# A change to a kernel

A Trainium2 kernel in raw Bass. Each change is traced through the code before it is run; then its result is given, and at the end why.

## The inputs

From the reference program:

~~~python
D_MODEL = 1024
BATCH = 1
SEQ = 512
DEPTH = 2
GRID_W = 64
CTX_LEN = 256
N_BRANCH = 3
MIX_W = 512
HEAD_DIM = 64
N_HEADS = MIX_W // HEAD_DIM
CONV_WIDTH = 3
D_DECAY_LORA = 64
D_AAA_LORA = 64
D_GATE_LORA = 128
NA_ROWS = 8
NA_COLS = 16
D_FF = -(-(8 * D_MODEL) // (3 * 256)) * 256
ROPE_THETA = 10000.0
EPS = 1e-6
LN_X_EPS = 64e-5
NEG_INF = -1e30
C_CONV = 3 * MIX_W
C_RWKV = 3 * MIX_W + D_DECAY_LORA + D_AAA_LORA
C_ATTN = 3 * MIX_W
C_GATE = N_BRANCH * D_MODEL
D_IN = C_CONV + C_RWKV + D_GATE_LORA + C_ATTN + C_GATE
IN_SPLITS = [C_CONV, C_CONV + C_RWKV, C_CONV + C_RWKV + D_GATE_LORA, C_CONV + C_RWKV + D_GATE_LORA + C_ATTN]
RWKV_SPLITS = [MIX_W, 2 * MIX_W, 3 * MIX_W, 3 * MIX_W + D_DECAY_LORA]
kernel_name = 'hybrid_conv_rwkv7_natten_dit'
_drawn_inputs = setup_inputs
def setup_inputs(seed: int = 0) -> dict:
    key = jax.random.key(seed)
    ks = jax.random.split(key, 26)
    f32 = jnp.float32
    def nrm(k, shape, s):
        return s * jax.random.normal(k, shape, f32)
    return {
        'x': nrm(ks[0], (BATCH, SEQ, D_MODEL), 1.0),
        'c': nrm(ks[1], (BATCH, D_MODEL), 1.0),
        'ctx': nrm(ks[2], (BATCH, CTX_LEN, D_MODEL), 1.0),
        'c_ctx': nrm(ks[3], (D_MODEL,), 1.0),
        'w_ada': nrm(ks[4], (DEPTH, D_MODEL, 6 * D_MODEL), D_MODEL ** -0.5),
        'b_ada': nrm(ks[5], (DEPTH, 6 * D_MODEL), 0.01),
        'norm_g': 1.0 + nrm(ks[6], (DEPTH, 4, D_MODEL), 0.05),
        'w_in': nrm(ks[7], (DEPTH, D_MODEL, D_IN), D_MODEL ** -0.5),
        'conv_w': nrm(ks[8], (DEPTH, CONV_WIDTH, MIX_W), CONV_WIDTH ** -0.5),
        'rwkv_mu': jax.random.uniform(ks[9], (DEPTH, 2, C_RWKV), f32, 0.0, 1.0),
        'rwkv_w0': jax.random.uniform(ks[10], (DEPTH, 2, MIX_W), f32, -6.0, 0.0),
        'rwkv_w2': nrm(ks[11], (DEPTH, 2, D_DECAY_LORA, MIX_W), 0.1 * D_DECAY_LORA ** -0.5),
        'rwkv_a0': nrm(ks[12], (DEPTH, 2, MIX_W), 0.1),
        'rwkv_a2': nrm(ks[13], (DEPTH, 2, D_AAA_LORA, MIX_W), 0.5 * D_AAA_LORA ** -0.5),
        'rwkv_kk': 0.85 + nrm(ks[14], (DEPTH, MIX_W), 0.05),
        'rwkv_ka': 1.0 + nrm(ks[15], (DEPTH, MIX_W), 0.05),
        'rwkv_rk': nrm(ks[16], (DEPTH, N_HEADS, HEAD_DIM), 0.1),
        'rwkv_g2': nrm(ks[17], (DEPTH, D_GATE_LORA, MIX_W), D_GATE_LORA ** -0.5),
        'lnx_g': 1.0 + nrm(ks[18], (DEPTH, MIX_W), 0.05),
        'lnx_b': nrm(ks[19], (DEPTH, MIX_W), 0.01),
        'na_rpb': nrm(ks[20], (DEPTH, N_HEADS, 2 * NA_ROWS - 1, 2 * NA_COLS - 1), 0.1),
        'w_up': nrm(ks[21], (DEPTH, N_BRANCH, MIX_W, D_MODEL), MIX_W ** -0.5),
        'w_o': nrm(ks[22], (DEPTH, D_MODEL, D_MODEL), D_MODEL ** -0.5),
        'w_ffn_in': nrm(ks[23], (DEPTH, D_MODEL, 2 * D_FF), D_MODEL ** -0.5),
        'w_ffn_out': nrm(ks[24], (DEPTH, D_FF, D_MODEL), D_FF ** -0.5),
    }
def setup_inputs(seed=0):
    import zlib
    import numpy as np
    out = dict(_drawn_inputs(seed))
    spreads = {}
    factors = {'rwkv_w2': 8.0, 'rwkv_a0': 5.367, 'lnx_g': 6.225, 'lnx_b': 46.086, 'na_rpb': 24.054}
    for name, (base, spread) in spreads.items():
        noise = np.random.default_rng([zlib.crc32(name.encode()), seed]).standard_normal(out[name].shape)
        drawn = base * np.exp(spread * noise) if base else spread * noise
        out[name] = __import__('jax').numpy.asarray(drawn.astype(out[name].dtype))
    for name, factor in factors.items():
        out[name] = (out[name] * factor).astype(out[name].dtype)
    return out
~~~

## The kernel

This version passes the check below. Parts that the changes do not touch are left out, as marked.

~~~python
import math
from contextlib import ExitStack
import numpy as np
import concourse.bass as bass
from concourse import mybir
D, SEQ, CTX, DEPTH, MIX, HD, FF = 1024, 512, 256, 2, 512, 64, 2816
P = 128
T = CTX + SEQ
GW, GR = 64, SEQ // 64
NROW, NCOL = 8, 16
KD, KM, NJ = D // P, MIX // P, FF // P
HP = MIX // P
# ... lines 13 to 66 left out
    def __init__(self, sem, passes=1, per=1, primed=0):
        self.sem, self.passes, self.per, self.primed = sem, passes, per, primed
        self.total = primed + passes * per
    def ready(self, use, i, k=1):
        return i * self.per + (use * self.total + self.primed + k)
    def free(self, use, i, k=1):
        return i * self.per + (use * self.total + k)
def program(nc, a, debug=None):
    F = mybir.dt.float32
    R = mybir.dt.float32r
# ... lines 77 to 80 left out
    with ctx:
        def sb(name, n):
            return ctx.enter_context(nc.sbuf_tensor(name, [P, n], F))
        def sem(name):
            return ctx.enter_context(nc.semaphore(name))
# ... lines 86 to 96 left out
        def both(name, n):
            with nc.sbuf_tensor(name, [P, n], F) as whole:
                pass
            return whole, ctx.enter_context(nc.sbuf_tensor(name + "_rounded", [P, n], R))
        resid, resid_r = both("resid", KD * T)
        hx, hx_r = both("hx", KD * T)
        slots, slots_r = zip(*[both(f"slot{s}", 8 * P) for s in range(4)])
        NA_ = 9216 + 25984
        with nc.sbuf_tensor("arena", [P, NA_], F) as arena:
            pass
        with nc.sbuf_tensor("branches_low", [P, 3 * HP * T], R) as br_lo, nc.sbuf_tensor("branches_high", [P, 3 * HP * T], R) as br_hi:
            pass
        win_hi = ctx.enter_context(nc.sbuf_tensor("branch_weights_high", [P, 3 * 8 * P], R))
        sb("arena_low", NJ * T - 3 * 8 * P)
        hx_hi, hx_lo, w_parts = [ctx.enter_context(nc.sbuf_tensor(name, [P, n], R))
# ... lines 112 to 144 left out
        slab_used = [sem(f"slab_used_{s}") for s in range(4)]
# ... lines 146 to 160 left out
        lora_high = sem("lora_weights_rounded")
# ... lines 162 to 164 left out
        segs_of = lambda l, all_tokens=False: [0, 1] if (l == 0 or all_tokens) else [1]
# ... lines 166 to 172 left out
        def phase_barrier(e, name):
            phase_arrive(e, name)
# ... lines 175 to 181 stand in the diff
            STREAM.append(((l, "ffn_in"), NJ // 2, (1, 1, 1, 1)))
            STREAM.append(((l, "ffn_out"), 2, (1, 5, 5, 0)))
        before, sofar = {}, [0] * 4
        for key, passes, uses in STREAM:
# ... lines 186 to 190 left out
        def wait_slab(pe, l, phase, s, i, k=0):
            pe.wait_ge(slab_full[s], nth(l, phase, s, i, k) * 16 + 16)
        def block(s, j):
            return slots[s][:, j * P:(j + 1) * P]
        def products(outs, blocks, rhs, segs, done_before=None):
# ... lines 196 to 209 left out
        WIN_HI = [win_hi[:, s * 8 * P:(s + 1) * 8 * P] for s in range(3)]
        slab_split = [sem(f"slab_split_{s}") for s in range(2)]
        def hx_product(out, high, low, k, s):
            c0, c1 = SEGS[s]
            w = slice(k * P, (k + 1) * P)
            return split_products(out, high[:, w], low[:, w], MIX_HI[:, k, c0:c1], MIX_LO[:, k, c0:c1], k == 0, k == KD - 1)
        def hx_products(outs, slot, segs, done_before=None):
            for s in segs:
                for k in range(KD):
                    first, last = hx_product(outs[s], WIN_HI[slot], slots_r[slot], k, s)
                    if done_before is not None:
                        first.then_inc(done_before, 1)
                        done_before = None
            return last
        def pair(i, width=(CTX, SEQ)):
            return [bank[i][:, 0:width[0]], bank[i + 1][:, 0:width[1]]]
        def sync_program(sp):
            def load(l, phase, s, i, k, src, cols=8 * P):
                sp.wait_ge(slab_used[s], nth(l, phase, s, i, k) + 1)
# ... lines 229 to 244 stand in the diff
                stage_sp(sp, l, PRO, -1, 0)
                for hp in range(HP - 1):
                    stage_sp(sp, l, BODY, hp, hp + 1)
                stage_sp(sp, l, TAIL, HP - 1, HP)
                tile_load(sp, l, NRW + 3)
# ... lines 250 to 297 left out
            return last
        def add_bias(l, j, n, ps):
            return nc.vector.tensor_tensor(MOD[l][:, bass.ds(j, n), :], ps.rearrange("p (j s) -> p j s", s=2),
                                           bada[:, bass.ds(j + l * NADA, n)].unsqueeze(2).to_broadcast([P, n, 2]), ALU.add)
        ROWS0 = arena[:, NJ * T:NJ * T + 4 * P]
        ADA_SLAB = [hx[:, j * 8 * P:(j + 1) * 8 * P] for j in range(6)] + [arena[:, (2 + j) * 8 * P:(3 + j) * 8 * P] for j in range(10)]
        STATS_AFTER = {0: (0, 1), 1: (2,), 2: (3, 4), 3: (5,), 4: (6, 7)}
        def opening_pe(pe):
            pe.wait_ge(silu_done, 1)
            def rows(j):
                pe.wait_ge(ada_full[j], 16)
                ada_rows(ADA_SLAB[j], bank[2 * (j // 4 % 2)][:, j % 4 * P:(j % 4 + 1) * P])
# ... lines 310 to 357 left out
        def square(act, use, k, src, dst, reuse=True):
# ... lines 359 to 377 left out
        def stats_pe(pe, use, segs, tiles=range(KD)):
# ... lines 379 to 401 left out
        def rest_dve(dve, use, half, k, lo):
# ... lines 403 to 407 left out
            nc.vector.tensor_tensor(rest[:, k, lo:T], WHOLE[half][k % 4][:, lo:T], high[:, k, lo:T], ALU.subtract).then_inc(norm_rest.sem, 1)
# ... lines 409 to 428 left out
        def norm_act(act, use, half, segs):
            for k in range(KD):
# ... lines 431 to 437 left out
                if k % 2 == 0:
                    for s in segs:
# ... lines 440 to 445 stand in the diff
        def add_dve(dve, use, half, segs, Y):
            lo = SEGS[segs[0]][0]
# ... lines 448 to 456 left out
        ZSEG = [(1, 1 + CTX), (2 + CTX, 2 + T)]
        def conv_step(dve, l, i, j):
            def tile(k, s):
                return CT[:, k, SEGS[s][0]:SEGS[s][1]]
# ... lines 461 to 494 left out
        ZR = [rw(T + 3) for _ in range(3)]
        WIDE_AT = rw.at
        wide = rw(10 * W1)
        TMP = [wide[:, i * W1:(i + 1) * W1] for i in range(8)]
# ... lines 499 to 523 left out
        PRO, BODY, TAIL, ATT = "pro", "body", "tail", "attention"
        TILES_IN = {PRO: 11, BODY: 9, TAIL: 6, ATT: 4}
        FIRST_TILE = {(PRO, -1): 0}
# ... lines 527 to 530 left out
        NT = len(TILES)
        NRW = FIRST_TILE[ATT, 0]
# ... lines 533 to 544 left out
        def tile_bank(l, g, s):
            if len(tile_segs(l, g)) == 2:
                return s
            return 1 - sum(len(tile_segs(l, y)) == 1 for y in range(g)) % 2
        def tile_out(l, g, s):
            return bank[6 + tile_bank(l, g, s)][:, 0:SEGS[s][1] - SEGS[s][0]]
# ... lines 551 to 553 left out
        def seg_count(l, g, s):
            return sum(s in tile_segs(x, y) for x in range(l + 1) for y in range(NT if x < l else g + 1))
# ... lines 556 to 582 left out
        rw_tables = sem("rwkv_tables_loaded")
        lora_prod = sem("lora_products")
        lora_copy = sem("lora_copied")
        lora_mix = sem("lora_mixed")
        lora_act = sem("lora_activated")
        w_high = Count(sem("mix_weights_rounded"), NT)
        w_low = Count(sem("mix_weight_rests"), NT)
        seg_prod = [sem(f"tile_products_{s}") for s in range(2)]
        seg_taken = [sem(f"tile_taken_{s}") for s in range(2)]
        spilled = [Count(sem(f"tile_in_dram_{b}"), (spill_no(NRW - 1) + 3 - b) // 3, 16) for b in range(3)]
        att_spilled = [Count(sem(f"attention_tile_in_dram_{b}"), (NT - NRW) // 2, 16) for b in range(2)]
# ... lines 594 to 612 left out
        def weights_high(g):
            return WIN_HI[g % 3] if g < NRW + 3 else WIN_ATT[g % 2]
        class Banks:
            def __init__(self, pe):
                self.pe, self.busy, self.slot_before = pe, [None, None], None
            def free(self, s):
                if self.busy[s] is not None:
                    self.pe.wait_ge(*self.busy[s])
        def tile_steps(pe, l, g, segs, banks_of, mark, rows_due):
            slot = g % 3
            for s in segs:
                for k in range(KD):
                    if k == 0:
                        pe.wait_ge(w_low.sem, w_low.ready(l, g))
                        banks_of.free(tile_bank(l, g, s))
                    first, last = hx_product(tile_out(l, g, s), weights_high(g), slots_r[slot], k, s)
                    if banks_of.slot_before is not None:
                        first.then_inc(slab_used[banks_of.slot_before], 1)
                        banks_of.slot_before = None
                    if k == KD - 1:
                        last.then_inc(seg_prod[s], 1)
# ... lines 634 to 651 left out
        def tile_load(sp, l, g):
            s = g % 3
            sp.wait_ge(slab_used[s], nth(l, "rwkv", s, 0, g // 3) + 1)
            sp.dma_start(slots[s][:, :], a["w_mix"][l, g]).then_inc(slab_full[s], 16)
        def rows_load(sp, c):
            if c < 2:
                sp.wait_ge(slab_used[3], nth(0, "rwkv", 3, 0, 0) + 1)
# ... lines 659 to 661 left out
        def tile_round(act, l, g):
            wait_slab(act, l, "rwkv", g % 3, 0, g // 3)
            nc.scalar.activation(weights_high(g), slots[g % 3][:, :], ACT.Copy).then_inc(w_high.sem, 1)
        def tile_rest(pool, l, g):
            pool.wait_ge(w_high.sem, w_high.ready(l, g))
            for half in (slice(0, 4 * P), slice(4 * P, 8 * P)):
                last = nc.gpsimd.tensor_tensor(slots_r[g % 3][:, half], slots[g % 3][:, half], weights_high(g)[:, half], ALU.subtract)
            last.then_inc(w_low.sem, 1)
# ... lines 670 to 692 stand in the diff
            for s in range(2):
                nc.scalar.activation(ZL[:, ZSEG[s][0]:ZSEG[s][1]], pair(0)[s], ACT.Copy)
            act.drain().then_inc(lora_copy, 1)
# ... lines 696 to 701 stand in the diff
            last.then_inc(lora_act, 1)
        def lora_dve(dve, l):
            for z in [ZL] + ZR:
# ... lines 705 to 727 left out
        def stage_pe(pe, l, st, hp, hq):
            stage = 0 if st == PRO else hp + 1
            at_bank = Banks(pe)
            g0 = FIRST_TILE[st, hp]
            where = [0]
            def mark(name):
                gap_of[l, st, hp, name] = where[0]
            outs = [1, 0] if l == 0 else [1]
            both_done = 2 // len(outs)
            def small(name, s, lhs, rhs, done, taken_by, count=1):
                at_bank.free(s)
                nc.tensor.matmul(pair(6)[s], lhs, rhs, start=True, stop=True).then_inc(done.sem, count)
# ... lines 740 to 742 left out
            def tile(t, part=None):
                g = g0 + t
                segs = [s for s in tile_order(g) if s in tile_segs(l, g) and part in (None, s)]
                def rows_due(k):
                    for c in rows_of(l, g)[(k == 6):(k == 6) + 1] if k in (3, 6) else []:
                        rows_pe(pe, c, at_bank)
                        mark(("rows", c))
                        yield 0.5
                yield from tile_steps(pe, l, g, segs, at_bank, mark, rows_due)
# ... lines 752 to 757 stand in the diff
                    r = slice(64 * x, 64 * x + 64)
                    for s in (1, 0):
# ... lines 760 to 771 left out
            def gate_of_readout():
                for s in outs:
                    yield small("gt", s, SMALL[:, 2 * P:3 * P], SG[:, SEGS[s][0]:SEGS[s][1]], post_pe, (post_act.sem, post_act.ready(l, hp, 2 - s)), both_done)
                nc.tensor.drain().then_inc(small_free.sem, 1)
            def sum_of_readout(j):
                for s in outs:
                    if s == 1:
                        pe.wait_ge(*((post_dve.sem, post_dve.ready(l, hp, 1)) if j == 0 else (post_act.sem, post_act.ready(l, hp, 3))))
                    yield small(("sum", j), s, SAME, TMP[2 * j][:, SEGS[s][0]:SEGS[s][1]], post_pe,
# ... lines 781 to 791 stand in the diff
                    yield from decay_and_rate(1)
                    nc.tensor.drain().then_inc(small_free.sem, 1)
# ... lines 794 to 837 left out
            def weight(t0, t1):
                return sum(KD * sum(COST[s] for s in tile_segs(l, g0 + t)) + 0.5 * len(rows_of(l, g0 + t)) for t in range(t0, t1))
            out_cost = sum(COST[s] for s in outs)
# ... lines 841 to 847 stand in the diff
                spans = [weight(0, 5) / 5] * 5 + [weight(5, 6) + read]
            def fill(b, i, parts):
                where[0] = GAPS * b + i
                filler.upto(sum(spans[:b]) + spans[b] * parts)
# ... lines 852 to 860 left out
            nc.tensor.drain().then_inc(slab_used[at_bank.slot_before], 1)
            for s in range(2):
                at_bank.free(s)
        def blocks_of(st):
            return [st != PRO] * 5 + [st != TAIL]
        def stage_act(act, l, st, hp, hq):
            g0, nt = FIRST_TILE[st, hp], TILES_IN[st]
            at = lambda name: gap_of[l, st, hp, name]
            outs = [1, 0] if l == 0 else [1]
            both_done, lo = 2 // len(outs), SEGS[outs[-1]][0]
            def rounding():
                for g in range(g0 + 2, g0 + nt + 2):
# ... lines 873 to 879 stand in the diff
                    for s in segs:
                        yield at((g, s))
# ... lines 882 to 885 left out
                        act.wait_ge(seg_prod[s], seg_count(l, g, s))
                        dst = ZR[i][:, ZSEG[s][0]:ZSEG[s][1]] if kind == "head" else SPILL[b][:, SEGS[s][0]:SEGS[s][1]]
                        nc.scalar.activation(dst, tile_out(l, g, s), ACT.Copy).then_inc(seg_taken[s], 1)
                    if kind != "head":
                        yield at((g, segs[-1])) + 1
                        act.wait_ge(seg_taken[segs[-1]], seg_count(l, g, segs[-1]))
# ... lines 892 to 927 left out
            def readout():
                yield at("gt")
                act.wait_ge(made.sem, made.ready(l, hq if st == BODY else hp, 8))
                for s in outs:
                    act.wait_ge(post_pe.sem, post_pe.ready(l, hp, 2 - s))
                    nc.scalar.activation(TMP[4][:, SEGS[s][0]:SEGS[s][1]], pair(6)[s], ACT.Copy).then_inc(post_act.sem, both_done)
# ... lines 934 to 938 left out
                for s in outs:
                    act.wait_ge(post_pe.sem, post_pe.ready(l, hp, 6 - s))
                    nc.scalar.activation(TMP[3][:, SEGS[s][0]:SEGS[s][1]], pair(6)[s], ACT.Ln, scale=1.0 / HD, bias=one[:, 1:2]).then_inc(post_act.sem, both_done)
# ... lines 942 to 955 left out
        def stage_dve(dve, l, st, hp, hq):
            g0 = FIRST_TILE[st, hp]
            at = lambda name: gap_of[l, st, hp, name]
            outs = [1, 0] if l == 0 else [1]
            both_done, lo, tlo = 2 // len(outs), SEGS[outs[-1]][0], TSEG[outs[-1]][0]
            def rows():
                for g in range(g0, g0 + TILES_IN[st]):
                    for c in rows_of(l, g):
                        yield at(("rows", c))
# ... lines 965 to 971 stand in the diff
                    elif st == BODY:
                        dve.wait_ge(stored[o].sem, stored[o].ready(l, hp, 64))
                def mix(o, d, out):
                    off = -1 if d == 0 else 1
                    if d == 0:
                        s, g_o = min(tile_segs(l, g0 + HEAD_TILE[o])), g0 + HEAD_TILE[o]
                        dve.wait_ge(seg_taken[s], seg_count(l, g_o, s))
                    c = tlo if o == 0 else 0
                    nc.vector.tensor_tensor(out[:, c:], ZR[HEAD_TILE[o]][:, 1 + off + c:1 + off + W1], ZR[HEAD_TILE[o]][:, 1 + c:1 + W1], ALU.subtract)
                    dve.drain()
                def mixed(o, d, out):
                    c = tlo if o == 0 else 0
                    return nc.vector.scalar_tensor_tensor(out=out[:, c:], in0=out[:, c:], scalar=mu(d, o), in1=ZR[HEAD_TILE[o]][:, 1 + c:1 + W1], op0=ALU.mult, op1=ALU.add)
                for d in range(2):
                    k = 8 * d
                    g = max(g + 1, at((g0, 0)) + 1)
# ... lines 988 to 1013 stand in the diff
                    yield g
                    dve.wait_ge(pre_act.sem, pre_act.ready(l, hq, k + 2))
                    for (t0, t1), (c0, c1) in zip(TSEG, SEGS):
# ... lines 1017 to 1051 stand in the diff
                    dve.drain()
                    if d == 0:
                        g = max(g + 1, at((g0 + 2, 0)) + 1)
# ... lines 1055 to 1068 stand in the diff
                    nc.vector.tensor_tensor(TMP[1], TMP[1], E2, ALU.mult).then_inc(made.sem, 1)
                    assert g < at(("bonus", d))
                    g = at(("bonus", d))
                    yield g
                    for s in outs:
                        (c0, c1), (t0, t1) = SEGS[s], TSEG[s]
# ... lines 1075 to 1094 stand in the diff
                ready = hq if st == BODY else hp
                yield 5 * GAPS - 1
# ... lines 1097 to 1102 left out
                for s in outs:
# ... lines 1104 to 1133 left out
        def stage_sp(sp, l, st, hp, hq):
# ... lines 1135 to 1148 left out
            def stage_load(h, n):
# ... lines 1150 to 1153 left out
                for j in range(2):
                    if st != PRO or n:
# ... lines 1156 to 1158 left out
            def next_load(t):
                for c in rows_of(l, g0 + t):
                    if c + 2 < NROWS:
                        rows_load(sp, c + 2)
# ... lines 1163 to 1170 stand in the diff
                    rows_load(sp, 1)
                for t in range(11):
# ... lines 1173 to 1338 left out
        def block_act(act, l, hp, n, between, after_readout, read):
# ... lines 1340 to 1344 left out
            for j in range(2):
# ... lines 1346 to 1350 left out
                nc.scalar.activation(UU[j][:, 4:6].rearrange("p x h t -> p (x h t)"), C[j][:, 2 * P:4 * P], ACT.Copy).then_inc(blk_act[j].sem, 1)
            between(0)
            for j in range(2):
                on_pe(j, 3)
                nc.scalar.activation(WR[j][:, :, 1, :], C[j][:, 0:P].rearrange("p (h j) -> p h j", h=2), ACT.Copy).then_inc(blk_act[j].sem, 1)
            for i in range(1, 11):
                between(i)
            for j in range(2):
                on_pe(j, 14)
                zq = A[j][:, 0:4 * HD].rearrange("p (h o j) -> p h o j", h=2, o=2)
                nc.scalar.activation(ZZ[j], zq[:, :, 0, :], ACT.Copy).then_inc(blk_act[j].sem, 1)
# ... lines 1362 to 1381 left out
        def block_dve(dve, l, hp, n, between):
# ... lines 1383 to 1419 left out
                  .then_inc(blk_dve[j].sem, 1)
            between(12)
# ... lines 1422 to 1429 stand in the diff
            stage_pe(pe, l, TAIL, HP - 1, HP)
        def rwkv_act(act, l):
# ... lines 1432 to 1439 stand in the diff
            stage_act(act, l, TAIL, HP - 1, HP)
        def rwkv_dve(dve, l):
# ... lines 1442 to 1447 left out
            dve.wait_ge(rw_tables, 16 * (l + 1))
            stage_dve(dve, l, PRO, -1, 0)
            for hp in range(HP - 1):
                stage_dve(dve, l, BODY, hp, hp + 1)
# ... lines 1452 to 1458 stand in the diff
                        kind, i = tile_kind(y)
                        if kind == "side" and 3 <= i < 6:
# ... lines 1461 to 1469 left out
        at = Carve(WS0)
# ... lines 1471 to 1479 left out
        at = Carve(ZR_AT)
# ... lines 1481 to 1483 left out
        at = Carve(WIDE_AT + 5 * W1)
# ... lines 1485 to 1494 left out
        at = Carve(NJ * T + 2 * KD * T + 2 * 8 * P)
# ... lines 1496 to 1498 left out
        at = Carve(SPILL_ATT_AT)
# ... lines 1500 to 1537 left out
        def attn_pe(pe, l):
            at_bank, where, rows_left = Banks(pe), [0], []
            ps = pairs(l)
            def mark(name):
                gap_of[l, ATT, 0, name] = where[0]
# ... lines 1543 to 1619 left out
            nc.tensor.drain().then_inc(slab_used[at_bank.slot_before], 1)
# ... lines 1621 to 1625 left out
        def attn_act(act, l):
# ... lines 1627 to 1633 left out
            def eviction():
                for g in range(NRW, NT):
                    segs = [s for s in (1, 0) if s in tile_segs(l, g)]
                    y, b = spill_no(g), spill_no(g) % 2
                    for s in segs:
# ... lines 1639 to 1641 left out
                        act.wait_ge(seg_prod[s], seg_count(l, g, s))
                        nc.scalar.activation(SPILL_ATT[b][:, SEGS[s][0]:SEGS[s][1]], tile_out(l, g, s), ACT.Copy).then_inc(seg_taken[s], 1)
# ... lines 1644 to 1769 left out
        def copy_out(dve, l, hp, ps, p):
# ... lines 1771 to 1773 left out
            if lat:
                g0 = 3 - g
# ... lines 1776 to 1801 left out
        def attn_pool(pool, l):
# ... lines 1803 to 1805 left out
            for hp in range(HP):
# ... lines 1807 to 1809 left out
                g0 = FIRST_TILE[ATT, hp]
# ... lines 1811 to 1825 left out
        BR_HI, BR_LO = [x[:, :].rearrange("p (n k t) -> p n k t", n=3, k=HP) for x in (br_hi, br_lo)]
        GATE = [mg(3 * T).rearrange("p (n t) -> p n t", n=3) for _ in range(2)]
        MT = NSQ[0]
        W_HI, W_LO = [[w_parts[:, (2 * n + b) * 8 * P:(2 * n + b + 1) * 8 * P] for b in range(2)] for n in range(2)]
# ... lines 1830 to 1846 left out
        def merge_pe(pe, l):
            pe.sem_inc(m_prod.sem, 2)
            def six(i, opening):
                for u in range(NM):
# ... lines 1851 to 1862 left out
                    for s in segs_of(l):
                        c0, c1 = SEGS[s]
                        for k in range(KM):
                            w = slice(k * P, (k + 1) * P)
                            _, last = split_products(pair(2 * (u % 4))[s], W_HI[u % 2][:, w], W_LO[u % 2][:, w], BR_HI[:, n, k, c0:c1], BR_LO[:, n, k, c0:c1],
# ... lines 1868 to 1927 left out
        def merge_dve(dve, l):
# ... lines 1929 to 1934 left out
            with dve.Fori(0, KD // 2) as i:
                for u in range(NM):
# ... lines 1937 to 1951 left out
                    if n == 2:
# ... lines 1953 to 1955 left out
                        nc.vector.tensor_tensor(rest, whole, high, ALU.subtract).then_inc(mg_split.sem, 1)
# ... lines 1957 to 1994 left out
        def out_act(act, l):
            segs, use = segs_of(l), 4 * l + 1
            act.preload_act_table_set(LOGEXP)
            for m in range(KD + 1):
                if m < KD:
# ... lines 2000 to 2003 left out
                    nc.scalar.activation(W_HI[m % 2], slots[m % 4][:, :], ACT.Copy).then_inc(y_high.sem, 1)
# ... lines 2005 to 2008 left out
        def out_pool(pool, l):
            for m in range(KD):
                pool.wait_ge(y_high.sem, y_high.ready(l, 0, m + 1))
                nc.gpsimd.tensor_tensor(W_LO[m % 2], slots[m % 4][:, :], W_HI[m % 2], ALU.subtract).then_inc(y_low.sem, 1)
                pool.drain().then_inc(slab_used[m % 4], 1)
# ... lines 2014 to 2017 left out
        MID_HI, MID_LO = [[x[:, b * 2 * T:(b + 1) * 2 * T].rearrange("p (k t) -> p k t", k=2) for b in range(2)] for x in (hx_hi, hx_lo)]
# ... lines 2019 to 2038 left out
        OUT_HI, OUT_LO = W_HI + [hx_r[:, 4 * T:4 * T + 8 * P]], W_LO + [hx_r[:, 4 * T + 8 * P:4 * T + 16 * P]]
        def ffn_pe(pe, l):
# ... lines 2041 to 2066 left out
            def slab(h, m, s, idx):
# ... lines 2068 to 2070 left out
                for t in range(4):
# ... lines 2072 to 2075 left out
                    for k in range(2):
                        w = slice((k * 4 + t) * P, (k * 4 + t + 1) * P)
                        for seg in segs:
                            c0, c1 = SEGS[seg]
                            _, last = split_products(pair(2 * t)[seg], OUT_HI[b][:, w], OUT_LO[b][:, w], MID_HI[b][:, k, c0:c1], MID_LO[b][:, k, c0:c1],
# ... lines 2081 to 2089 left out
        def ffn_round(act, l, i, u):
            wait_slab(act, l, "ffn_in", u, i)
            return nc.scalar.activation(W_HI[u % 2], slots[u][:, :], ACT.Copy).then_inc(f_high.sem, 1)
        def ffn_act(act, l):
# ... lines 2094 to 2107 left out
            def slab(h, m, s, idx):
                wait_slab(act, l, "ffn_out", s, h, idx)
                act.wait_ge(o_used, slab_no(l, h, m) + 1)
                nc.scalar.activation(OUT_HI[part(h, m, s)], slots[s][:, :], ACT.Copy).then_inc(o_high, 1)
# ... lines 2112 to 2117 left out
            def copy_half(h):
                for t in range(4):
                    act.wait_ge(g_prod, 8 * l + 4 * h + t + 1)
# ... lines 2121 to 2126 stand in the diff
            nc.gpsimd.tensor_tensor(W_LO[u % 2], slots[u][:, :], W_HI[u % 2], ALU.subtract).then_inc(f_low.sem, 1)
            pool.drain().then_inc(slab_used[u], 1)
        def ffn_pool(pool, l):
# ... lines 2130 to 2134 left out
            def slab(h, m, s, idx):
                pool.wait_ge(o_high, slab_no(l, h, m) + 1)
                nc.gpsimd.tensor_tensor(OUT_LO[part(h, m, s)], slots[s][:, :], OUT_HI[part(h, m, s)], ALU.subtract).then_inc(o_low, 1)
                pool.drain().then_inc(slab_used[s], 1)
            for h in range(2):
                each_out_slab(pool, h, slab)
        def ffn_dve(dve, l):
# ... lines 2142 to 2150 left out
            def slab(h, m, s, idx):
# ... lines 2152 to 2156 left out
                nc.vector.tensor_tensor(MID_LO[b][:, :, lo:T], src, MID_HI[b][:, :, lo:T], ALU.subtract).then_inc(o_mid, 1)
# ... lines 2158 to 2167 left out
        def _(pe):
            for s in range(4):
                pe.sem_inc(slab_used[s], 1)
# ... lines 2171 to 2185 left out
        def _(sp):
            sync_program(sp)
            for k in range(KD):
                sp.wait_ge(added.sem, added.ready(2 * DEPTH - 1, k))
# ... lines 2190 to 2192 left out
        def _(act):
# ... lines 2194 to 2209 left out
        def _(dve):
# ... lines 2211 to 2235 left out
        def _(pool):
# ... lines 2237 to 2239 left out
            for l in range(DEPTH):
                lora_pool(pool, l)
                wait_rest(pool, 2 * l, KD - 1)
                pool.dma_start(RC, a["rwkv_tables"]).then_inc(rw_tables, 16)
# ... lines 2244 to 2260 left out
def layout(x, c, ctx, c_ctx, w_ada, b_ada, norm_g, w_in, conv_w, rwkv_mu, rwkv_w0, rwkv_w2, rwkv_a0, rwkv_a2,
# ... lines 2262 to 2273 left out
    for l in range(DEPTH):
# ... lines 2275 to 2294 left out
        mix = head(0) + list(gt[0:8])
# ... lines 2296 to 2321 left out
def build(nc):
    F = mybir.dt.float32
# ... lines 2324 to 2341 left out
~~~

## The check

Each version is built for the chip and then run in the instruction-level simulator with its race detector on. The run must end, and the outputs must be finite and agree with the reference within bounds. A version can fail by a data race, a semaphore race, a deadlock, NaN or inf, wrong values, a read of memory that it has not written, or a refusal by the build. The simulator fills memory that was never written with NaN and refuses most reads of bytes that still belong to an earlier tile.

## Change 1, to the kernel above

~~~diff
--- before.py
+++ after.py
@@ -175,7 +175,7 @@
             phase_wait(e, name)
         STREAM = []
         for l in range(DEPTH):
-            STREAM.append(((l, "lora"), 1, (1, 1, 0, 0)))
+            STREAM.append(((l, "lora"), 1, (0, 0, 1, 1)))
             STREAM.append(((l, "rwkv"), 1, (20, 20, 20, 0)))
             STREAM.append(((l, "merge"), KD // 2, (2, 2, 2, 0)))
             STREAM.append(((l, "out"), 2, (1, 1, 1, 1)))
@@ -229,16 +229,21 @@
                 sp.dma_start(slots[s][:, 0:cols], src.rearrange("a p n -> p (a n)")).then_inc(slab_full[s], 16)
             def tile(name, l, j):
                 return a[name][l, bass.ds(j, 1), :, :]
-            def lora_load(l):
-                for s in range(2):
-                    load(l, "lora", s, 0, 0, a["w_lora"][l, s:s + 1, :, :])
+            def lora_load(l, s):
+                load(l, "lora", LORA_SLOT[s], 0, 0, a["w_lora"][l, s:s + 1, :, :])
             for j in range(2 * KD):
                 sp.dma_start(ADA_SLAB[j], a["w_ada"][0, j]).then_inc(ada_full[j], 16)
                 if j == KD - 1:
-                    lora_load(0)
+                    lora_load(0, 0)
+                    lora_load(0, 1)
+            for g in range(2):
+                tile_load(sp, 0, g)
             for l in range(DEPTH):
                 if l:
-                    lora_load(l)
+                    lora_load(l, 0)
+                    for g in range(2):
+                        tile_load(sp, l, g)
+                    lora_load(l, 1)
                     for k in range(KD):
                         sp.wait_ge(added.sem, added.ready(1, k))
                         sp.dma_start(a["resid_dram"][:, k * T:(k + 1) * T], RES[:, k, :]).then_inc(tile_moved[k], 16)
@@ -440,6 +445,8 @@
                         gain, shift = affine(use, half, k, s)
                         last = nc.scalar.activation(of_norm(half)[0][:, k, SEGS[s][0]:SEGS[s][1]], NTMP[half][k % 2][:, SEGS[s][0]:SEGS[s][1]], ACT.Identity, bias=shift, scale=gain)
                     last.then_inc(norm_high["act"].sem, 1)
+                if use == 0 and k in (1, 5):
+                    tile_round(act, 0, k // 4)
         def wait_normed(pe, use, k):
             wait_high(pe, use, k)
             wait_rest(pe, use, k)
@@ -670,23 +677,42 @@
         def tile_order(g):
             st, _, t = TILES[g]
             return [0, 1] if (st, t) in ((BODY, 8), (TAIL, 5)) else [1, 0]
+        LORA_SLOT = [3, 2]
+        LORA_HI = [w_parts[:, 3 * 8 * P:4 * 8 * P], WIN_HI[2]]
         def lora_pe(pe, l):
-            pe.wait_ge(slab_split[0], l + 1)
-            for k in range(KD):
-                wait_normed(pe, 2 * l, k)
-                for s in range(2):
-                    _, last = hx_product(pair(0)[s], WIN_HI[0], slots_r[0], k, s)
-            last.then_inc(lora_prod, 1)
-            pe.wait_ge(slab_split[1], l + 1)
-            hx_products(pair(2), 1, segs_of(l), slab_used[0]).then_inc(lora_prod, 1)
-            nc.tensor.drain().then_inc(slab_used[1], 1)
+            lag = 1 if l else 3
+            for k in range(KD + lag):
+                if k < KD:
+                    wait_normed(pe, 2 * l, k)
+                    for x, segs in ((0, [0, 1]), (1, segs_of(l))):
+                        if k == 0:
+                            pe.wait_ge(slab_split[x], l + 1)
+                        for s in segs:
+                            _, last = hx_product(pair(2 * x)[s], LORA_HI[x], slots_r[LORA_SLOT[x]], k, s)
+                        if k == KD - 1:
+                            last.then_inc(lora_prod, 1)
+                if k == lag:
+                    pe.wait_ge(w_low.sem, w_low.ready(l, 0))
+                if k >= lag:
+                    for s in tile_order(0):
+                        _, last = hx_product(tile_out(l, 0, s), weights_high(0), slots_r[0], k - lag, s)
+                        if k - lag == KD - 1:
+                            last.then_inc(seg_prod[s], 1)
+            for x in (1, 0):
+                nc.tensor.drain().then_inc(slab_used[LORA_SLOT[x]], 1)
         def lora_round(act, l, s):
-            wait_slab(act, l, "lora", s, 0, 0)
-            nc.scalar.activation(WIN_HI[s], slots[s][:, :], ACT.Copy).then_inc(lora_high, 1)
+            wait_slab(act, l, "lora", LORA_SLOT[s], 0, 0)
+            nc.scalar.activation(LORA_HI[s], slots[LORA_SLOT[s]][:, :], ACT.Copy).then_inc(lora_high, 1)
         def lora_pool(pool, l):
+            if l:
+                for g in range(2):
+                    tile_rest(pool, l, g)
             for s in range(2):
                 pool.wait_ge(lora_high, 2 * l + s + 1)
-                nc.gpsimd.tensor_tensor(slots_r[s][:, :], slots[s][:, :], WIN_HI[s], ALU.subtract).then_inc(slab_split[s], 1)
+                nc.gpsimd.tensor_tensor(slots_r[LORA_SLOT[s]][:, :], slots[LORA_SLOT[s]][:, :], LORA_HI[s], ALU.subtract).then_inc(slab_split[s], 1)
+            if l == 0:
+                for g in range(2):
+                    tile_rest(pool, l, g)
         def lora_act_(act, l):
             act.wait_ge(lora_mix, 3 * l + 1)
             act.wait_ge(lora_prod, 2 * l + 1)
@@ -696,6 +722,9 @@
             act.wait_ge(lora_prod, 2 * l + 2)
             for s in segs_of(l):
                 nc.scalar.activation(SG[:, SEGS[s][0]:SEGS[s][1]], pair(2)[s], ACT.Sigmoid)
+            for s in tile_order(0):
+                act.wait_ge(seg_prod[s], seg_count(l, 0, s))
+                nc.scalar.activation(ZR[0][:, ZSEG[s][0]:ZSEG[s][1]], tile_out(l, 0, s), ACT.Copy).then_inc(seg_taken[s], 1)
             for d in range(2):
                 act.wait_ge(lora_mix, 3 * l + 2 + d)
                 last = nc.scalar.activation(LD[0:64, d, :], LD[0:64, d, :], ACT.Tanh)
@@ -752,6 +781,8 @@
                 if part in (None, tile_order(g)[1]):
                     at_bank.slot_before = g % 3
             def decay_and_rate(d):
+                if d == 0 and st == PRO:
+                    pe.wait_ge(lora_act, l + 1)
                 if d == 0:
                     pe.wait_ge(small_full, (l * (HP + 1) + stage) * 16 + 16 if st == PRO else hp * 16 + (l * (HP + 1) + 2) * 16)
                 for x in range(2):
@@ -781,11 +812,14 @@
                                 (post_dve.sem, post_dve.ready(l, hp, 3 - s)) if j == 0 else (post_act.sem, post_act.ready(l, hp, 5 - s)), both_done)
             def steps():
                 if st == PRO:
-                    yield from tile(0)
+                    for s in tile_order(0):
+                        at_bank.busy[tile_bank(l, 0, s)] = (seg_taken[s], seg_count(l, 0, s))
+                        mark((0, s))
+                    at_bank.slot_before = 0
+                    yield from tile(1)
                     yield from decay_and_rate(0)
-                    yield from tile(1)
+                    yield from tile(2)
                     yield from key_norm(0)
-                    yield from tile(2)
                     yield from tile(3)
                     yield from bonus_sum(0)
                     yield from tile(4)
@@ -841,7 +875,7 @@
             prep, read = 6 * 1.25 * sum(COST) + 2 * 1.25 * out_cost, 3 * 1.25 * out_cost
             filler = Filler(steps())
             if st == PRO:
-                spans = [(weight(0, 9) + prep) / 5] * 5 + [weight(9, 11)]
+                spans = [(weight(1, 9) + prep) / 5] * 5 + [weight(9, 11)]
             elif st == BODY:
                 spans = [(weight(0, 9) + prep + read) / 6] * 6
             else:
@@ -873,7 +907,7 @@
                     yield at((g - 2, 1))
                     tile_round(act, l, g)
             def eviction():
-                for g in range(g0, g0 + nt):
+                for g in range(g0 + (st == PRO), g0 + nt):
                     kind, i = tile_kind(g)
                     segs = [s for s in tile_order(g) if s in tile_segs(l, g)]
                     y, b = spill_no(g), spill_no(g) % 3
@@ -965,7 +999,7 @@
                         rows_dve(dve, c)
             def preparation():
                 mu = lambda d, o: vec[:, bass.ds(hq + (V_MU + (d * 3 + o) * HP), 1)]
-                g = 0
+                g, pace = 0, 0 if st == PRO else 1
                 def before_writing(o, d):
                     if d == 1:
                         dve.wait_ge(stored[o].sem, stored[o].ready(l, hq, 32))
@@ -988,26 +1022,26 @@
                     yield g
                     before_writing(1, d)
                     mix(1, d, TMP[1])
-                    g += 1
+                    g += pace
                     yield g
                     mixed(1, d, TMP[1])
                     dve.drain()
-                    g += 1
+                    g += pace
                     yield g
                     nc.vector.tensor_scalar(TMP[7], TMP[1], vec[:, bass.ds(hq + V_KK, 1)], None, ALU.mult).then_inc(pre_dve.sem, 1)
                     if d:
                         before_writing(2, d)
-                        g += 1
+                        g += pace
                         yield g
                         mix(0, d, TMP[0])
-                        g += 1
+                        g += pace
                         yield g
                         mixed(0, d, TMP[0])
                         before_writing(0, d)
-                        g += 1
+                        g += pace
                         yield g
                         mix(2, d, TMP[2])
-                        g += 1
+                        g += pace
                         yield g
                         mixed(2, d, TMP[2]).then_inc(made.sem, 1)
                     g = max(g + 1, at(("a", d)) + 1)
@@ -1017,35 +1051,42 @@
                         sl = slice(None) if d == 0 else slice(None, None, -1)
                         nc.vector.tensor_tensor_scan(TMP[4][:, t0:t1][:, sl], KEEP[d][:, c0:c1][:, sl], TMP[3][:, t0:t1][:, sl], 0.0, ALU.mult, ALU.add)
                     dve.drain()
-                    g += 1
+                    g += pace
                     yield g
                     before_writing(3, d)
                     nc.vector.tensor_tensor(E3, TMP[4], TMP[3], ALU.subtract).then_inc(pre_dve.sem, 1)
+                    if d == 0 and st == PRO:
+                        g = max(g + 1, at((g0 + 1, outs[-1])) + 1)
+                        yield g
+                        mix(0, d, TMP[0])
+                        g += pace
+                        yield g
+                        mixed(0, d, TMP[0])
                     assert g < at(("norm", d))
                     g = at(("norm", d))
                     yield g
                     for s in (1, 0):
                         dve.wait_ge(pre_prod.sem, pre_prod.ready(l, hq, k + 6 - s))
                         nc.vector.tensor_scalar(TMP[6][:, TSEG[s][0]:TSEG[s][1]], pair(6)[s], 1e-24, None, ALU.max).then_inc(pre_dve.sem, 1)
-                    if d == 0:
+                    if d == 0 and st != PRO:
                         g = max(g + 1, at((g0 + 1, outs[-1])) + 1)
                         yield g
                         before_writing(2, d)
                         mix(0, d, TMP[0])
-                        g += 1
+                        g += pace
                         yield g
                         mixed(0, d, TMP[0])
-                    g += 1
+                    g += pace
                     yield g
                     dve.wait_ge(pre_act.sem, pre_act.ready(l, hq, k + 4))
                     if d:
                         dve.drain()
                     nc.vector.tensor_scalar(TMP[3], TMP[5], vec[:, bass.ds(hq + V_KA, 1)], omka[:, bass.ds(hq, 1)], ALU.mult, ALU.add)
                     dve.drain()
-                    g += 1
+                    g += pace
                     yield g
                     nc.vector.tensor_tensor(TMP[1], TMP[1], TMP[3], ALU.mult).then_inc(pre_dve.sem, 1)
-                    g += 1
+                    g += pace
                     yield g
                     dve.wait_ge(pre_act.sem, pre_act.ready(l, hq, k + 8))
                     nc.vector.tensor_tensor(TMP[7], TMP[7], TMP[6], ALU.mult)
@@ -1055,14 +1096,14 @@
                         yield g
                         before_writing(0, d)
                         mix(2, d, TMP[2])
-                        g += 1
+                        g += pace
                         yield g
                         mixed(2, d, TMP[2]).then_inc(made.sem, 1)
-                    g += 1
+                    g += pace
                     yield g
                     nc.vector.scalar_tensor_tensor(out=TMP[6][:, tlo:], in0=TMP[0][:, tlo:], scalar=vec[:, bass.ds(hq + V_RK, 1)], in1=TMP[1][:, tlo:], op0=ALU.mult, op1=ALU.mult)\
                       .then_inc(pre_dve.sem, 1)
-                    g += 1
+                    g += pace
                     yield g
                     if l:
                         dve.drain()
@@ -1075,20 +1116,20 @@
                         dst = bonus(hq)[:, c0:c1] if d == 0 else TMP[6][:, c0:c1]
                         dve.wait_ge(pre_prod.sem, pre_prod.ready(l, hq, k + 8 - s))
                         nc.vector.tensor_tensor(dst, pair(6)[s], TMP[2][:, t0:t1], ALU.mult).then_inc(pre_dve.sem, both_done)
-                    g += 1
+                    g += pace
                     yield g
                     nc.vector.tensor_tensor(TMP[0][:, tlo:], TMP[0][:, tlo:], TMP[4][:, tlo:], ALU.mult).then_inc(made.sem, 1)
-                    g += 1
+                    g += pace
                     yield g
                     nc.vector.scalar_tensor_tensor(out=E3, in0=TMP[7], scalar=-1.0, in1=E3, op0=ALU.mult, op1=ALU.mult).then_inc(made.sem, 1)
-                    g += 1
+                    g += pace
                     yield g
                     nc.vector.tensor_tensor(TMP[5], TMP[7], TMP[5], ALU.mult)
                     dve.drain()
-                    g += 1
+                    g += pace
                     yield g
                     nc.vector.tensor_tensor(TMP[5], TMP[5], E2, ALU.mult).then_inc(made.sem, 1)
-                g += 1
+                g += pace
                 yield g
                 nc.vector.tensor_tensor(bonus(hq)[:, lo:T], bonus(hq)[:, lo:T], TMP[6][:, lo:T], ALU.add)
             def readout():
@@ -1163,8 +1204,7 @@
                 tile_load(sp, l, g0 + t + 3)
             g0 = FIRST_TILE[st, hp]
             if st == PRO:
-                for t in range(3):
-                    tile_load(sp, l, t)
+                tile_load(sp, l, 2)
                 small_load(True)
                 if l == 0:
                     rows_load(sp, 0)
@@ -1422,8 +1462,6 @@
             between(13)
         def rwkv_pe(pe, l):
             lora_pe(pe, l)
-            pe.wait_ge(lora_act, l + 1)
-            pe.wait_ge(rw_tables, 16 * (l + 1))
             stage_pe(pe, l, PRO, -1, 0)
             for hp in range(HP - 1):
                 stage_pe(pe, l, BODY, hp, hp + 1)
@@ -1432,8 +1470,6 @@
             for d in range(2):
                 act.sem_inc(blk_act[d].sem, 2)
             lora_act_(act, l)
-            for g in range(2):
-                tile_round(act, l, g)
             stage_act(act, l, PRO, -1, 0)
             for hp in range(HP - 1):
                 stage_act(act, l, BODY, hp, hp + 1)
@@ -1452,7 +1488,7 @@
             stage_dve(dve, l, TAIL, HP - 1, HP)
         def rwkv_pool(pool, l):
             tail = FIRST_TILE[TAIL, HP - 1]
-            for g in range(NRW + 2):
+            for g in range(2, NRW + 2):
                 if g == tail + 3:
                     pool.wait_ge(made.sem, made.ready(l, HP - 1, 10))
                     for y in range(NT):
@@ -2121,6 +2157,9 @@
                     evict_and_square(act, l, 1, 4 * l + 3, 4 * h + t, pair(2 * t), YF[:, 4 * h + t], segs_of(l), h == 1 and t >= 2)
             each_out_slab(act, 0, slab, begun=True)
             each_out_slab(act, 1, slab, lambda: copy_half(0))
+            if l < DEPTH - 1:
+                for g in range(2):
+                    tile_round(act, l + 1, g)
             copy_half(1)
         def ffn_rest(pool, l, i, u):
             pool.wait_ge(f_high.sem, f_high.ready(l, i, u + 1))
~~~

### Trace

1. Hunks in order.
- STREAM: lora uses move from slots 0, 1 to slots 3, 2.
- SP: `lora_load(l, s)`; tiles 0 and 1 of the mix weights load early into slots 0 and 1.
- `norm_act`: at use 0, k 1 and 5, `tile_round(act, 0, k // 4)` writes WIN_HI[0] and WIN_HI[1].
- `lora_pe`, `lora_round`, `lora_pool`: LORA_HI is w_parts block 3 and WIN_HI[2]; banks 0-3 take lora, 6-7 take tile 0.
- `lora_act_`: tile 0 goes to ZR[0], `seg_taken`.
- `stage_pe`: `lora_act` wait moves to `decay_and_rate`; tile 0 is only marked; span weights start at tile 1.
- ACT eviction skips tile 0 in PRO.
- DVE preparation: `pace` 0 in PRO, and `mix(0)` moves before the norm.
- PRO loads only tile 2; `rwkv_pe` loses two waits, `rwkv_act` two rounds; `rwkv_pool` starts at 2; `ffn_act` rounds two tiles of the next layer.

2. Slot counts, layer 0. Each `slab_used` starts at 1. Lora loads in slots 3 and 2 need 1. Tiles 0 and 1 have nth 0 in slots 0 and 1 and need 1. Tile 2 has nth 1 in slot 2 and needs 2, given by `for x in (1, 0): nc.tensor.drain().then_inc(slab_used[LORA_SLOT[x]], 1)`. `rows_load` for c < 2 waits on `nth(0, "rwkv", 3, 0, 0) + 1`, now 2, from the same loop. Slot 0 is released by `at_bank.slot_before = 0`, which attaches the increment to tile 1's first matmul. The counts agree.

3. Layer 1 loads. SP waits for slot 3, then slots 0, 1, 2, all released by layer 0's ffn. Can ACT's `tile_round(act, l + 1, g)` before `copy_half(1)` deadlock? The load of tile 0 needs Pool's `pool.drain().then_inc(slab_used[s], 1)` for the last ffn_out slab in slot 0; Pool needs `o_high`, which ACT has already produced in `each_out_slab(act, 1, ...)`. Nothing in that chain needs `copy_half(1)`. No cycle.

4. What does that round overwrite? win_hi is arena columns 0 to 3071, and the arena's first NJ * T = 16896 columns, by the name arena_low and its size, look like the ffn's hidden tiles. WIN_HI[0:2] covers tiles 0, 1 and part of 2. If the half runs in ascending order, those are read in its first two slabs of eleven. ACT's last slab waits `o_used`, incremented after products that needed DVE's `o_mid`. So the early reads precede the rounds.

5. w_high and w_low order. ACT rounds 0, 1, then from `g0 + 2`. Pool does rests 0 and 1 in `lora_pool`, then `range(2, NRW + 2)`. In layer 0 Pool does lora first and tiles next; ACT must do its lora rounds by the time PE first waits on `slab_split`, and PE waits on `w_low.ready(0, 0)` at k = 3, after ACT's round at k = 1. In layer 1 Pool does the tiles first, which fits rounds made in `ffn_act`. No circle appears.

6. PE loop. Layer 0, lag 3: k = 0 to 2 only lora; k = 3 waits w_low and issues tile k 0; k = 10 issues tile k 7 and increments `seg_prod`. lora_prod increments twice at k = 7, x = 0 then x = 1, matching `2 * l + 1` and `2 * l + 2`. Six interleaved groups sit in banks 0, 1, 2, 3, 6, 7, one each. The Trainium skill (PSUM page) says that two groups open at once clash when they share bank and quadrant; these do not. In layer 1 banks 6 and 7 were read by `copy_half(1)`; wait_normed(0) follows the whole sum of squares, hence those reads.

7. Opening banks. Ada rows use `bank[2 * (j // 4 % 2)]`, banks 0 and 2. Lora now opens bank 2 at k = 0 rather than after all k. Could a row eviction still be reading it? The 16 slabs form the first 2048 modulation columns, the gain and shift of the first norm. Norm of k = 0 needs at least one from the second eight, but slabs 12-15 go to bank 2 last. The lines that evict and those of the statistics banks are left out; this stays open.

8. WIN_HI[2] is arena 2048 to 3071. ADA_SLAB[6] is `arena[:, 2 * 8 * P:3 * 8 * P]`, the same bytes. Slab 6 is read by PE in group 1. Does `lora_round(act, 0, 1)` wait for that? It waits only on slot 2's load, which is issued after slab 7. ACT's place for the call is left out. What ACT does earlier matters: squares feed `STATS_AFTER = {0: (0, 1), 1: (2,), ...}`, with statistics 2 after group 1 if the keys are groups; only if they are, and ACT's squares reuse buffers released by PE, would finishing square 7 imply slab 6 was read. If the rounds come before the squares, it is a race. Printed lines do not decide it.

9. LORA_HI[0] is w_parts block 3, that is W_LO[1], which ffn_out in layer 0 reads as OUT_LO. A lora round placed after `ffn_act` follows `copy_half(1)`, whose `g_prod` waits cover the last products. The call site is left out, but Pool's new order (tiles, then lora) fits it. WIN_HI[2] before tile 2 is rewritten: its load waits for PE's lora drain, and ACT waits on the load. Closed.

10. Removed waits. `lora_act` is now taken at `if d == 0 and st == PRO`, before LD's first matmul. `rw_tables` covers the tables; DVE still waits on it before `stage_dve`, and PE's later `small` products wait on DVE or ACT results. Tile 1 needs neither.

11. ZR[0]. ACT writes columns of ZSEG after `lora_mix` 3l + 1; `lora_dve` sets up ZR before that and the padding columns 0, 257 and 770 are outside ZSEG. DVE's `mix` waits `seg_taken` of the smaller segment, which is copied last as tile 0 goes [1, 0]. PE's `busy` entries use the same counts.

12. DVE's moved `mix(0)`: it ends in `dve.drain()`, still after E3's read of TMP[3]; `mixed(0)` writes TMP[0], and the drain after the TMP[3] write precedes TMP[0]'s first reader. The dropped `before_writing(2, d)` acts at d = 0 only in BODY. PE's new order puts tile 1 before decay and tile 2 before the norm, so the wait on tile 1 and `assert g < at(("norm", d))` have room.

13. `pace = 0` puts DVE steps at one gap, ahead of `rows()` at later gaps. Could DVE wait on `pre_act` k + 8 while PE needs a row evicted first? It would need ACT to be held by a tile evicted after that row within a few gaps. ACT's steps are left out. Also, skipping tile 0 drops any rows of `rows_of(0, 0)`; that table is left out, and a row there would fail at `at(("rows", c))` during building.

14. Weighing. The counts, drains and moved waits close. The riskiest new access is the write of WIN_HI[2] over ADA_SLAB[6]; the likely closing order is ACT's squares behind `STATS_AFTER`, not seen in full. If something fails first, it would be that race, then a hang through the compressed pace. The forecast is that the version passes.

Verdict before the run: it passes the check (chance of passing: 62 in 100).

### Result

The version failed with a data race.

~~~text
RaceCondition: Single-core race (core 0)
READ(arena) without proper synchronization with prior op WRITE(branch_weights_high) which is Activation instruction #19, but this READ is only synchronized with Activation instructions through #17.
Prior Instruction I-24138 : ACT Activation wait:S[slab_full_2]>=16 out=[dt.float32r@branch_weights_high_set+2048:[[3072, 128], [1, 1024]]] in=[dt.float32@slot2_set:[[1024, 128], [1, 1024]], 0, 1, 0] func=ActivationFunctionType.Copy  update:S[lora_weights_rounded]++1
Current Instruction I-143 :  PE Matmult wait:S[ada_slab_loaded_6]>=16 out=[dt.float32@banks_set+1280:[[4096, 32], [1, 128]]] in=[dt.float32@arena_set+2048:[[35200, 128], [1, 128]], dt.float32@cin_set:[[256, 128], [1, 32]]] start_tensor_calc=True stop_tensor_calc=False tile_size=(128, 32) tile_position=(0, 0) 
~~~

## Trying a fix

Step 8 found it: Activation #19 is `lora_round(act, 0, 1)`, writing `WIN_HI[2]` at arena 2048; I-143 reads `ADA_SLAB[6]` there, synchronized with Activation only through #17. That write's own wait is only on `slab_full_2`. ACT must wait for PE's completed slab 6 read, so PE signals it explicitly.

~~~diff
--- before.py
+++ after.py
@@ -308,4 +308,5 @@
         ADA_SLAB = [hx[:, j * 8 * P:(j + 1) * 8 * P] for j in range(6)] + [arena[:, (2 + j) * 8 * P:(3 + j) * 8 * P] for j in range(10)]
         STATS_AFTER = {0: (0, 1), 1: (2,), 2: (3, 4), 3: (5,), 4: (6, 7)}
+        ada_six_read = sem("ada_slab_6_read")
         def opening_pe(pe):
             pe.wait_ge(silu_done, 1)
@@ -313,4 +314,6 @@
                 pe.wait_ge(ada_full[j], 16)
                 ada_rows(ADA_SLAB[j], bank[2 * (j // 4 % 2)][:, j % 4 * P:(j % 4 + 1) * P])
+                if j == 6:
+                    nc.tensor.drain().then_inc(ada_six_read, 1)
                 if j % 4 == 3:
                     nc.tensor.drain().then_inc(ada_prod.sem, 1)
@@ -702,4 +705,6 @@
                 nc.tensor.drain().then_inc(slab_used[LORA_SLOT[x]], 1)
         def lora_round(act, l, s):
+            if l == 0 and s == 1:
+                act.wait_ge(ada_six_read, 1)
             wait_slab(act, l, "lora", LORA_SLOT[s], 0, 0)
             nc.scalar.activation(LORA_HI[s], slots[LORA_SLOT[s]][:, :], ACT.Copy).then_inc(lora_high, 1)
~~~

The drain makes the new count follow every matmul that reads slab 6, and ACT writes the shared bytes only after it. PE reaches slab 6 needing ACT only through #17, before the waiting round, so no circle is likely. One more semaphore is allocated, and the total is not printed. The larger risk is a second fault that this race hid, such as the reuse of bank 2 or the DVE pace. Chance of passing: 66 in 100.

The patched version passed the check.

The run confirms that the wait orders the write behind slab 6's read and closes no circle in the simulator; the patched version was not run on a chip. It cures the fault. It gives up overlap: the drain empties PE before slab 7, and ACT's later work also waits. Slot 2's opening increment, `pe.sem_inc(slab_used[s], 1)`, could instead be attached to a drain behind that read, so that it follows the read's completion; SP's later loads would then wait too.

## Why change 1 failed

The rule comes from the check's message: two engines' accesses to the same bytes, at least one of them a write, need a semaphore order between them, direct or through other waits. A wait on a weight load gives no order against another engine's read of the bytes that the rounding writes, unless the load itself was held behind that read.

Before the change, position protected these lines: lora rounded into `WIN_HI[0]` and `WIN_HI[1]`, and the arena's ada slabs began just past them.

A chip would be exposed too: the Trainium skill's architecture page says that engines run in parallel, synchronize only through semaphores, and that unsynced access to the same memory is a real hazard.

The trace in hindsight. Step 8 found the exact pair and then made the order depend on where ACT calls the round, ending "Printed lines do not decide it". Step 14 named this race as the likeliest first failure, yet forecast a pass on the assumption that ACT's squares close it.

The printed code gave the warning: `ADA_SLAB` starts at `2 + j`, which leaves free just the two blocks that the old `lora_round` wrote, and the change takes a third without moving the slabs or adding a wait. `lora_load` comes after slab 7 on SP, but the issue of a load says nothing of PE's reading.

The possible hang of steps 13 and 14 is not borne out: the patched version keeps the `pace` lines and its run ended. Nor did bank 2, left open in step 7, bring a fault. The counts in steps 2 and 6 recompute correctly.

To carry over. When a change moves a write into another block of an aliased buffer, list every name for those bytes and check that semaphores, directly or through other waits, order the write after the older user's last access; an offset that spares only the old blocks may be a sign that position, not a semaphore, kept them apart.
